# A change to a kernel

A Trainium2 kernel in raw Bass. Each change is traced through the code before it is run; then its result is given, and at the end why.

## The inputs

From the reference program:

~~~python
D_MODEL = 1024
BATCH = 1
SEQ = 2048
DEPTH = 1
DEC_BATCH = 8
DEC_SEQ = 8
PAST_LEN = 16384
PAGE_SIZE = 128
MIX_WIDTH = D_MODEL
CONV_WIDTH = MIX_WIDTH // 2
CONV_GROUPS = 8
CONV_K = 3
M_WIDTH = MIX_WIDTH - CONV_WIDTH
M_HEADS = 4
HEAD_DIM = M_WIDTH // M_HEADS
N_META = 16
CHUNK = 128
EPS = 1e-6
PROJ_SPLITS = [CONV_WIDTH, CONV_WIDTH, CONV_WIDTH, CONV_WIDTH,
               M_WIDTH, M_WIDTH, M_WIDTH, M_WIDTH, M_WIDTH,
               M_HEADS, M_HEADS]
PROJ_WIDTH = sum(PROJ_SPLITS)
kernel_name = 'hymba_conv_mlstm_decode_step'
_drawn_inputs = setup_inputs
def setup_inputs(seed: int = 0) -> dict:
    key = jax.random.key(seed)
    ks = jax.random.split(key, 16)
    f32 = jnp.float32
    return {
        'x_prompt': jax.random.normal(ks[0], (BATCH, SEQ, D_MODEL), f32),
        'x_sample': jax.random.normal(ks[1], (DEC_BATCH, DEC_SEQ, D_MODEL), f32),
        'state_conv': jax.random.normal(ks[2], (DEC_BATCH, CONV_K - 1, CONV_WIDTH), f32),
        'state_mlstm_c': 0.5 * jax.random.normal(ks[3], (DEC_BATCH, M_HEADS, HEAD_DIM, HEAD_DIM), f32),
        'state_mlstm_n': 0.5 * jax.random.normal(ks[4], (DEC_BATCH, M_HEADS, HEAD_DIM), f32),
        'state_mlstm_m': jax.random.normal(ks[5], (DEC_BATCH, M_HEADS), f32),
        'meta_tokens': jax.random.normal(ks[6], (N_META, D_MODEL), f32),
        'norm_gain': 1.0 + 0.05 * jax.random.normal(ks[7], (D_MODEL,), f32),
        'w_in': jax.random.normal(ks[8], (D_MODEL, PROJ_WIDTH), f32) * D_MODEL ** -0.5,
        'conv_w': jax.random.normal(ks[9], (CONV_K, CONV_WIDTH), f32) * CONV_K ** -0.5,
        'b_igate': 0.1 * jax.random.normal(ks[10], (M_HEADS,), f32),
        'b_fgate': jnp.linspace(3.0, 6.0, M_HEADS, dtype=f32) + 0.1 * jax.random.normal(ks[11], (M_HEADS,), f32),
        'mh_norm_gain': 1.0 + 0.05 * jax.random.normal(ks[12], (M_WIDTH,), f32),
        'w_out': jax.random.normal(ks[13], (MIX_WIDTH, D_MODEL), f32) * MIX_WIDTH ** -0.5,
        'final_norm_gain': 1.0 + 0.05 * jax.random.normal(ks[14], (D_MODEL,), f32),
    }
def setup_inputs(seed=0):
    import zlib
    import numpy as np
    out = dict(_drawn_inputs(seed))
    spreads = {}
    factors = {'meta_tokens': 2.695, 'mh_norm_gain': 5.424}
    for name, (base, spread) in spreads.items():
        noise = np.random.default_rng([zlib.crc32(name.encode()), seed]).standard_normal(out[name].shape)
        drawn = base * np.exp(spread * noise) if base else spread * noise
        out[name] = __import__('jax').numpy.asarray(drawn.astype(out[name].dtype))
    for name, factor in factors.items():
        out[name] = (out[name] * factor).astype(out[name].dtype)
    return out
~~~

## The kernel

This version passes the check below. Parts that the changes do not touch are left out, as marked.

~~~python
import concourse.bass as bass
from concourse import mybir
from contextlib import ExitStack
F32 = mybir.dt.float32
F16 = mybir.dt.float16
BF16 = mybir.dt.bfloat16
ALU = mybir.AluOpType
ACT = mybir.ActivationFunctionType
P = 128
D = 1024
KT = D // P
SEQ = 2048
META = 16
DB, DS = 8, 8
MIX = META + DB * DS
H = 4
CW = 512
NB, CH = 4, 4
BT = CH * P
NTOK = MIX + SEQ
EPS = 1e-6
# ... lines 22 to 24 left out
K, V, Q, GC, HC, GB, ZC, O, ZM = range(9)
NT = 9
TILE_COL = {GB: 0, GC: CW, HC: 2 * CW, ZC: 3 * CW, Q: 4 * CW, K: 5 * CW, V: 6 * CW, O: 7 * CW, ZM: 8 * CW}
IG_COL, FG_COL = 9 * CW, 9 * CW + H
GR = 32 + H
DV1 = P + 1
STAGES = 3
XBUF = 3
SEGS = [(0, META)] + [(META + DS * i, DS) for i in range(DB)]
# ... lines 34 to 41 stand in the diff
    names = []
    for t in range(NT):
        names += [("mix", t)] if b == 0 else []
        names += {V: [] if first and b == 0 else ["hT"], Q: ["kT"], GC: ["vT"]}.get(t, [])
        names += [("x", r) for r in X_HALF.get(t, ()) + X_END.get(t, ())] if first else []
    return names
# ... lines 48 to 57 stand in the diff
    start = before + sum(len(uses(x, True)) for x in range(NB - 1))
    if first:
        return before + sum(len(uses(x, True)) for x in range(b)) + uses(b, True).index(name)
# ... lines 61 to 66 left out
def t1(g, b, name, first):
    return ordinal(t1_uses, T1_PRO, g, b, name, first)
def tok0(b):
    return MIX + BT * b
# ... lines 71 to 74 left out
        self.eng, self.sem, self.per_turn, self.n, self.base, self.last = eng, sem, per_turn, 0, 0, None
    def did(self, instruction):
        instruction.then_inc(self.sem, 1)
        self.n += 1
        self.last = (self.sem, self.base + self.n)
    def mark(self, instruction, sem, value):
        self.last = (sem, value)
# ... lines 82 to 91 left out
        self.start, self.base, self.last = self.n, (g - 1) * self.per_turn, None
    def leave(self, turns):
        assert self.n - self.start == self.per_turn, (self.sem, self.n - self.start, self.per_turn)
        self.base, self.last = (turns - 1) * self.per_turn, None
def build(nc, x_prompt, x_sample, state_conv, state_c, state_n, state_m, meta, norm_gain, w_in, conv_w,
# ... lines 97 to 99 left out
    with ctx:
# ... lines 101 to 103 left out
        def sem(name):
            return ctx.enter_context(nc.semaphore(name))
        xTh, xTl = sb("xTh", [P, KT, NTOK], F16), sb("xTl", [P, KT, NTOK], F16)
        Wh, Wl = sb("Wh", [P, NT, KT, P], F16), sb("Wl", [P, NT, KT, P], F16)
        Wgh, Wgl = sb("Wgh", [P, KT, GR], F16), sb("Wgl", [P, KT, GR], F16)
        rows = sb("rows", [P, NTOK])
        cols = sb("cols", [P, 1 + NB * CH, 3, H])
# ... lines 111 to 115 left out
        wgst = sb("wgst", [P, KT, 2 * H])
# ... lines 117 to 120 left out
        ident, ones = sb("ident", [P, P]), sb("ones", [P, P])
        identb, maskb = sb("identb", [P, P], BF16), sb("maskb", [P, P], BF16)
        mixmask = sb("mixmask", [MIX, MIX], BF16)
        segind = sb("segind", [MIX, DB])
        selh, seln = sb("selh", [P, H]), sb("seln", [P, H])
        gain, cwt, mhg = sb("gain", [P, KT]), sb("cwt", [P, H, 3]), sb("mhg", [P, H])
        biasg, halves = sb("biasg", [GR, 1]), sb("halves", [P, CH])
        gwork = sb("gwork", [64 + GR, BT])
        grow, trr = gwork[0:GR, :], gwork[64:64 + GR, :]
        gt, lf = fgain[0:H, 0:BT], fgain[0:H, BT:2 * BT]
        mst = sb("mst", [H, NB * CH + 2])
        sm0, smn = sb("sm0", [H, DB]), sb("smn", [H, DB])
        rl, drl = sb("rl", [H, DB]), sb("drl", [H, DB * H])
        rb, rbm = sb("rb", [68, BT]), sb("rbm", [68, MIX])
        kf, vf, qf = sb("kf", [P, BT]), sb("vf", [P, BT]), sb("qf", [P, BT])
        v1 = sb("v1", [P, CH, DV1])
# ... lines 137 to 147 left out
        um = sb("um", [P, META + 2 + DB * (DS + 2)])
        dpm, kwm, hnm = sb("dpm", [MIX, MIX]), sb("kwm", [MIX, P]), sb("hnm", [MIX, P])
        v1m, v1x = sb("v1m", [MIX, DV1]), sb("v1x", [MIX, DB, DV1])
        qm = sb("qm", [P, DB * (MIX + DS)])
# ... lines 152 to 157 left out
        ssx, msx, rsx = sb("ssx", [P, 17]), sb("msx", [P, 17]), sb("rsx", [P, 17])
        bank = [ctx.enter_context(nc.psum_tensor(f"bank{i}", [P, BT], F32)) for i in range(8)]
        PB, T0, T1, A, S, N = bank[0:2], bank[2], bank[3], bank[4], bank[5], bank[6:8]
        OUT = [bank[0:2], bank[4:6]]
# ... lines 162 to 168 stand in the diff
        tile_done, p_free = sem("tile_done"), [sem("p0_free"), sem("p1_free")]
        t0_full, t0_free, t1_full, t1_free = sem("t0_full"), sem("t0_free"), sem("t1_full"), sem("t1_free")
        a_full, a_free, s_full, s_free = sem("a_full"), sem("a_free"), sem("s_full"), sem("s_free")
        e_full, e_ready, n_full, n_free = sem("e_full"), sem("e_ready"), sem("n_full"), sem("n_free")
        gate_rows, g_abs, g_exp, g_ln, rows_ready, cols_ready = (
            sem(n) for n in ("gate_rows", "g_abs", "g_exp", "g_ln", "rows_ready", "cols_ready"))
        rb_ready, q_scaled, gc_used = sem("rb_ready"), sem("q_scaled"), sem("gc_used")
        tanh_zc, tanh_zm, g_done = sem("tanh_zc"), sem("tanh_zm"), sem("g_done")
        rec_ready, h_sq, h_ms, h_rs = sem("rec_ready"), sem("h_sq"), sem("h_ms"), sem("h_rs")
# ... lines 178 to 180 left out
        mx_exp, mx_q, mx_tanh_zc, mx_tanh_zm, mx_gc_used, mx_g = (
            sem(n) for n in ("mx_exp", "mx_q", "mx_tanh_zc", "mx_tanh_zm", "mx_gc_used", "mx_g"))
        mx_rec, mx_sq, mx_ms, mx_rs, mx_yc, mx_yc_high, mx_yc_low, mx_ym_high, mx_ym_low = (
            sem(n) for n in ("mx_rec", "mx_sq", "mx_ms", "mx_rs", "mx_yc", "mx_yc_high", "mx_yc_low",
                             "mx_ym_high", "mx_ym_low"))
        mx_out_c, mx_out_m, mx_v, mx_v_wide, mx_n, mx_states, cs_out = (
            sem(n) for n in ("mx_out_c", "mx_out_m", "mx_v", "mx_v_wide", "mx_n", "mx_states", "cs_out"))
        cn_meta, cn_out, dve_step, act_step, pool_step, out_sem = (
            sem(n) for n in ("cn_meta", "cn_out", "dve_step", "act_step", "pool_step", "out_sem"))
        wo_high, wo_low, finals = sem("wo_high"), sem("wo_low"), sem("finals")
# ... lines 191 to 197 stand in the diff
            return ap[:, META:MIX].rearrange("p (b t) -> p b t", t=DS)
        def wide(ap, n):
# ... lines 200 to 205 left out
        def load_w(queue, g, t):
            src = w_in[:, bass.ds(g * P + TILE_COL[t], P)].rearrange("(k p) c -> p k c", p=P)
            queue.dma_start(wst[t % STAGES][:, :, :], src).then_inc(w_in_s[t % STAGES], 16)
        def load_states(queue, g):
            src = state_c[:, bass.ds(g, 1), :, :].rearrange("b h d v -> d (b h) v")
            queue.dma_start(cs[:, :, 0:P], src).then_inc(cs_in, 16)
        block = ctx.enter_context(nc.Block())
        @block.sync
        def _(sp):
            def load_x(unit):
                s = unit % XBUF
                if unit >= XBUF:
                    sp.wait_ge(t0_full, t0_after_x(unit - XBUF))
                if unit == 0:
                    sp.dma_start(xs[0][0:META, :], meta).then_inc(x_in[0], 16)
                    sp.dma_start(xs[0][META:MIX, :], x_sample.rearrange("b t d -> (b t) d")).then_inc(x_in[0], 16)
                else:
                    r = (unit - 1) * P
                    sp.dma_start(xs[s][:, :], x_prompt[0, r:r + P, :]).then_inc(x_in[s], 16)
            def t0_after_x(unit):
                if unit <= CH:
                    return 2 * unit + 2
# ... lines 228 to 259 stand in the diff
                    sp.wait_ge(w_low, NT * H - STAGES + t + 1)
                else:
                    sp.wait_ge(wo_low, t - STAGES + 1)
                sp.dma_start(wst[t % STAGES][:, :, :],
                             w_out[:, t * P:(t + 1) * P].rearrange("(k p) c -> p k c", p=P)).then_inc(w_in_s[t % STAGES], 16)
            def load_y(slot, tok, n):
                for k in range(KT):
                    sp.dma_start(ybuf[slot][:, k, :, 0:n], y_mid[k, :, :, bass.ds(tok, n)]).then_inc(y_in[slot], 16)
            sp.dma_start(fgain[:, :], final_gain.rearrange("(o d) -> o d", o=1).broadcast_to([P, D])).then_inc(fg_in, 16)
# ... lines 269 to 286 left out
        def _(pool):
            made = [0]
            def step(ins):
                ins.then_inc(pool_step, 1)
                made[0] += 1
                pool.wait_ge(pool_step, made[0])
            pool.memset(biasg[:, :], 0.0).then_inc(bias_clear, 1)
            pool.wait_ge(bias_clear, 1)
            step(pool.memset(ident[:, :], 0.0))
# ... lines 296 to 332 stand in the diff
                dst = y_mid[bass.ds(g + H * part, 1), :, :, tok0(b):tok0(b) + BT].rearrange("k p s t -> p (k s) t")
                pool.dma_start(dst, yst[:, part, :, :]).then_inc(out, 16)
            def store_mixed(g, part):
                done, out = ((mx_yc_low, mx_out_c), (mx_ym_low, mx_out_m))[part]
                pool.wait_ge(done, g + 1)
                dst = y_mid[bass.ds(g + H * part, 1), :, :, 0:MIX].rearrange("k p s t -> p (k s) t")
                pool.dma_start(dst, ystm[:, part, :, :]).then_inc(out, 16)
            def pool_block(g, b, first):
# ... lines 341 to 354 stand in the diff
                    dst = c_s[:, bass.ds(g, 1), :, :].rearrange("b h d v -> d (b h) v")
# ... lines 356 to 358 left out
                pool.tensor_tensor(hrs[:, :], hms[:, :], halves[:, :], ALU.pow).then_inc(h_rs, 1)
                if b == 0:
                    store_mixed(g, 1)
# ... lines 362 to 369 stand in the diff
                pool_block(g - 1, NB - 1, False)
# ... lines 371 to 374 left out
            def b_tile(tile, n, c, dst):
                pool.wait_ge(b_ms, tile + 1)
                pool.tensor_tensor(rsx[0:n, c:c + 1], msx[0:n, c:c + 1], halves[0:n, 0:1], ALU.pow).then_inc(b_rs, 1)
# ... lines 378 to 397 left out
        def _(pe):
# ... lines 399 to 410 left out
            def x_round(unit, r, count):
                n = MIX if unit == 0 else P
                pe.wait_ge(x_scaled, unit + 1)
                use_t0(count)
                for k in range(4):
                    last = nc.tensor.transpose(T0[:, k * n:k * n + n], xs[unit % XBUF][0:n, (4 * r + k) * P:(4 * r + k + 1) * P],
                                               ident[0:n, 0:n])
                last.then_inc(t0_full, 1)
            def gates(rounds, tok, n, count):
                pe.wait_ge(x_low, rounds)
                use_t1(count)
                split_product(T1[0:GR, 0:n], Wgh, Wgl, 0, KT, tok, n).then_inc(t1_full, 1)
            def columns(units, n, segs, count):
                pe.wait_ge(rows_ready, units)
                use_t1(count)
                for c in range(1 if n == MIX else CH):
                    nc.tensor.transpose(T1[0:min(n, P), c * 64:c * 64 + GR], trr[:, c * P:c * P + min(n, P)], ident[64:64 + GR, 64:64 + GR])
                mm(T1[:, 256:256 + segs * H], ones[0:H, :], drl[:, 0:segs * H], start=True, stop=True).then_inc(t1_full, 1)
# ... lines 429 to 433 left out
            def chunk(g, b, c, first):
# ... lines 435 to 452 left out
                mm(kv[:, 0:DV1], kw[:, c * P:(c + 1) * P], v1[:, c, :], start=True, stop=True).then_inc(full, 1)
            def at_half(g, b, t, first):
                n = nth(g, b)
                if t == V and not (first and b == 0):
# ... lines 457 to 462 stand in the diff
                if t == GC:
                    bank_, left = evacuations(g, b, V)
                    pe.wait_ge(p_free[bank_], left + 1)
                    transposed(vf, t0(g, b, "vT", first))
                if t == ZC:
                    chunk(g, b, 0, first)
                if t == O:
                    chunk(g, b, 2, first)
# ... lines 471 to 478 stand in the diff
                    pe.wait_ge(rb_ready, n + 1)
# ... lines 480 to 486 left out
                    mm(N[0][:, :], ones[64:64 + H, :], rb[64:64 + H, :], start=True, stop=True).then_inc(e_full, 1)
# ... lines 488 to 504 left out
                if b == 1 and t in (V, Q, GC):
                    i0, i1 = SAMPLE_ROUNDS[t - V]
                    pe.wait_ge(mx_v_wide, g + 1)
# ... lines 508 to 513 stand in the diff
                if t == Q:
                    use_t1(t1(g, b, "args", first))
                    mm(T1[0:MIX, 0:MIX], rows[0:GR, 0:MIX], rbm[0:GR, :], start=True, stop=False)
                    mm(T1[0:MIX, 0:MIX], identb[0:MIX, 0:MIX], mixmask[:, :], start=False, stop=True)
                    mm(T1[:, P:P + MIX], ones[64:64 + H, :], rbm[64:64 + H, :], start=True, stop=True).then_inc(t1_full, 1)
                if t == GC:
                    pe.wait_ge(t0_free, t0(g, b, ("mix", V), first) + 1)
# ... lines 521 to 540 left out
            def pe_block(g, b, first):
                for t in range(NT):
                    if b == 0:
                        pe.wait_ge(w_low, g * NT + (t + 1))
# ... lines 545 to 550 left out
                    split_product(out, Wh[:, t, :, :], Wl[:, t, :, :], 0, KT // 2, tok0(b), BT)
# ... lines 552 to 570 stand in the diff
                pe_block(g - 1, NB - 1, False)
# ... lines 572 to 603 left out
        def _(act):
            order = Order(act, act_step, ACT_TURN)
            did, mark, fn = order.did, order.mark, order.after(nc.scalar.activation)
            def x_square(unit):
                n, s = (MIX if unit == 0 else P), unit % XBUF
                loads = unit // XBUF + (2 if s == 0 else 1)
                act.wait_ge(x_in[s], 16 * loads)
                mark(fn(junk[0:n, :], xs[s][0:n, :], ACT.Square, accum_out=ssx[0:n, unit:unit + 1]).then_inc(x_sq, 1), x_sq, unit + 1)
            def x_high_part(unit, r, count):
                n, tok = (MIX, 0) if unit == 0 else (P, MIX + (unit - 1) * P)
                i = 2 * unit + r
# ... lines 615 to 625 stand in the diff
            def columns_part(first_chunk, chunks_, n, count):
                act.wait_ge(t1_full, count + 1)
                src = T1[0:n, 0:64 * chunks_].rearrange("p (c k r) -> p c k r", k=2, r=32)[:, :, :, 0:H]
                for kind in range(2):
                    did(fn(cols[0:n, first_chunk:first_chunk + chunks_, kind, :], src[:, :, kind, :], ACT.Exp))
                if first_chunk == 0:
                    out = decs[:, :, :]
                else:
                    out = cols[:, first_chunk:first_chunk + chunks_, 2, :]
                k = DB if first_chunk == 0 else CH
                mark(fn(out, T1[:, 256:256 + k * H].rearrange("p (c h) -> p c h", h=H), ACT.Exp).then_inc(t1_free, 1), t1_free, count + 1)
            def split_w(g, t):
                act.wait_ge(w_in_s[t % STAGES], g * (16 * NT // STAGES) + 16 * (t // STAGES + 1))
                mark(fn(Wh[:, t, :, :], wst[t % STAGES][:, :, :], ACT.Copy, scale=WS).then_inc(w_high, 1), w_high, g * NT + (t + 1))
            def copy(out, src, scale):
                return fn(out, src, ACT.Copy, scale=scale)
            def mixed_start(g, b, t, first):
                count = t0(g, b, ("mix", t), first)
# ... lines 644 to 669 left out
            def at_half(g, b, t, first):
                if t == V and not (first and b == 0):
                    heads_high(g, b, t0(g, b, "hT", first))
                if t == GC:
                    act.wait_ge(t0_full, t0(g, b, "vT", first) + 1)
                    mark(fn(v1[:, :, 0:P], chunks(T0[:, :]), ACT.Copy).then_inc(t0_free, 1), t0_free, t0(g, b, "vT", first) + 1)
# ... lines 676 to 683 stand in the diff
                src, free = PB[i][:, :], p_free[i]
                if t in (HC, GB):
                    return
                act.wait_ge(tile_done, n * NT + (t + 1))
                if t == K:
                    mark(copy(kf[:, :], src, SK / WS).then_inc(free, 1), free, left + 1)
                if t == V:
                    mark(copy(vf[:, :], src, 1 / WS).then_inc(free, 1), free, left + 1)
# ... lines 692 to 705 left out
            def at_end(g, b, t, first):
# ... lines 707 to 736 left out
                if t == ZM and b == 0:
                    act.wait_ge(t1_free, t1(g, b, "hT", first) + 1)
# ... lines 739 to 748 stand in the diff
                        split_w(0, t + STAGES)
            def act_block(g, b, first, following):
                if following == "weights":
                    act.wait_ge(w_low, (g + 1) * NT - 1)
# ... lines 753 to 756 left out
                for t in range(NT):
# ... lines 758 to 762 left out
                    if following == "weights":
                        act.wait_ge(tile_done, nth(g, b) * NT + (t + 1))
                        split_w(g + 1, t)
                        if t < NT - 2:
                            act.wait_ge(w_low, (g + 1) * NT + t)
                            load_w(act, g + 1, t + 2)
# ... lines 769 to 793 stand in the diff
                order.enter(g)
# ... lines 795 to 808 left out
        def _(dve):
            order = Order(dve, dve_step, DVE_TURN)
            did, mark = order.did, order.mark
            tt, ts, stt, scan, copy, reciprocal, memset = (order.after(op) for op in (
                nc.vector.tensor_tensor, nc.vector.tensor_scalar, nc.vector.scalar_tensor_tensor,
                nc.vector.tensor_tensor_scan, nc.vector.tensor_copy, nc.vector.reciprocal, nc.vector.memset))
            def pick(out, src):
# ... lines 816 to 823 stand in the diff
                unit, r = divmod(i, 2)
                n, tok = (MIX, 0) if unit == 0 else (P, MIX + (unit - 1) * P)
                dve.wait_ge(x_high, i + 1)
                mark(tt(xTl[:, 4 * r:4 * r + 4, tok:tok + n], xtmp[i % 2][:, 0:4 * n].rearrange("p (k t) -> p k t", k=4),
                   xTh[:, 4 * r:4 * r + 4, tok:tok + n], ALU.subtract).then_inc(x_low, 1), x_low, i + 1)
            def x_gain(unit, r, count0):
                n, i = (MIX if unit == 0 else P), 2 * unit + r
# ... lines 831 to 840 stand in the diff
                for at, length, _ in segs:
                    sl = slice(at, at + length)
                    did(scan(bcum[:, sl], ones[0:H, 0:length], lf[:, sl], 0.0, ALU.mult, ALU.add))
                a = rows[0:H, tok:tok + n]
# ... lines 845 to 869 left out
            def block_segs(b):
                c0 = 1 + CH * b
                return [(P * c, P, (mst[:, c0 + c:c0 + c + 1], mst[:, c0 + c + 1:c0 + c + 2])) for c in range(CH)]
            def split_w(g, t):
                dve.wait_ge(w_high, g * NT + (t + 1))
                mark(stt(Wl[:, t, :, :], wst[t % STAGES][:, :, :], WS, Wh[:, t, :, :], ALU.mult, ALU.subtract).then_inc(w_low, 1), w_low, g * NT + (t + 1))
            def conv(out, w, g, tap):
                did(ts(out, tap(0), cwt[:, bass.ds(g, 1), 0], None, ALU.mult))
                for j in (1, 2):
                    did(stt(out, tap(j), cwt[:, bass.ds(g, 1), j], out, ALU.mult, ALU.add))
# ... lines 880 to 886 stand in the diff
                    dve.wait_ge(t0_full, at + 1)
                    dve.wait_ge(t0_free, t0(g, b, ("mix", GC), first) + 1)
# ... lines 889 to 893 left out
                    mark(pick(states, useg[:, :, DS:DS + 2]).then_inc(mx_gc_used, 1), mx_gc_used, g + 1)
# ... lines 895 to 922 left out
            def update(g, b, c):
# ... lines 924 to 926 left out
                mark(stt(cn[:, :], cn[:, :], sel[:, c, 2:3], kv[:, 0:DV1], ALU.mult, ALU.add).then_inc(free, 1), free, n * 3 + (2 + c // 2))
            def at_half(g, b, t, first):
                n = nth(g, b)
# ... lines 930 to 935 stand in the diff
                    if b == 0:
# ... lines 937 to 940 left out
                if t == O:
                    dve.wait_ge(s_free, n * 3 + 2)
                    update(g, b, 2)
                if first:
# ... lines 945 to 952 stand in the diff
                src, free = PB[i][:, :], p_free[i]
                if t == HC:
                    if b:
                        did(copy(u[:, 0:2], u[:, BT:BT + 2]))
                    dve.wait_ge(tile_done, n * NT + (t + 1))
# ... lines 958 to 977 left out
                if t == ZM:
                    j, before = evacuations(g, b, O)
                    dve.wait_ge(p_free[j], before + 1)
                    did(ts(to[:, :], to[:, :], 1.0, mhg[:, bass.ds(g, 1)], ALU.add, ALU.mult))
                    dve.wait_ge(tanh_zm, n + 1)
                    mark(stt(zs[:, :], tz[:, :], 1.0, src, ALU.add, ALU.mult).then_inc(free, 1), free, left + 1)
                    dve.wait_ge(free, left + 1)
# ... lines 985 to 990 stand in the diff
                dve.wait_ge(rows_ready, b + 2)
                did(pick(sel[:, :, :], cols[:, 1 + CH * b:1 + CH * (b + 1), :, bass.ds(g, 1)]
                                          .rearrange("p c k o -> p c (k o)")))
                if b == 0:
                    did(pick(selm[:, :], cols[0:MIX, 0, 0:2, bass.ds(g, 1)].rearrange("p k o -> p (k o)")))
                    did(pick(dselm[:, :], decs[:, :, bass.ds(g, 1)].rearrange("p k o -> p (k o)")))
                    right_factors(g, rbm, 0, MIX)
                mark(right_factors(g, rb, tok0(b), BT).then_inc(rb_ready, 1), rb_ready, n + 1)
            def right_factors(g, out, tok, n):
                one = bass.ds(g, 1)
                k = -(-n // P)
                ts(out[0:H, :].rearrange("p (c t) -> p c t", c=k), ones[0:H, 0:n // k].unsqueeze(1).broadcast_to([H, k, n // k]),
                   selh[0:H, one], None, ALU.mult)
                ts(out[32:GR, :], rows[64:64 + H, tok:tok + n], seln[64:64 + H, one], None, ALU.mult)
# ... lines 1005 to 1011 stand in the diff
                    mark(tt(eh[:, :], eh[:, :], qf[:, :], ALU.mult).then_inc(q_scaled, 1), q_scaled, n + 1)
                if t == GC:
# ... lines 1014 to 1045 left out
                if b == 1 and t in (V, Q, GC):
# ... lines 1047 to 1054 left out
                            did(ins)
                    if t == GC:
# ... lines 1057 to 1067 stand in the diff
                if t == Q:
                    dve.wait_ge(t1_free, t1(g, b, "args", first) + 1)
                    mark(tt(qdiag, samples(ehm), samples(qfm), ALU.mult).then_inc(mx_q, 1), mx_q, g + 1)
                if t == GC:
# ... lines 1072 to 1074 left out
                    mark(copy(v1m[:, 0:P], T1[0:MIX, P:2 * P]).then_inc(t1_free, 1), t1_free, at + 1)
# ... lines 1076 to 1102 left out
            def dve_block(g, b, first, following):
                for t in range(NT):
# ... lines 1105 to 1111 left out
                    if following == "output weights" and t < KT:
                        dve.wait_ge(wo_high, t + 1)
                        mark(stt(Wol[:, :, t * P:(t + 1) * P], wst[t % STAGES][:, :, :], WS, Woh[:, :, t * P:(t + 1) * P],
# ... lines 1115 to 1147 stand in the diff
                order.enter(g)
                dve_block(g - 1, NB - 1, False, "weights")
# ... lines 1150 to 1192 left out
~~~

## The check

Each version is built for the chip and then run in the instruction-level simulator with its race detector on. The run must end, and the outputs must be finite and agree with the reference within bounds. A version can fail by a data race, a semaphore race, a deadlock, NaN or inf, wrong values, a read of memory that it has not written, or a refusal by the build. The simulator fills memory that was never written with NaN and refuses most reads of bytes that still belong to an earlier tile.

## Change 1, to the kernel above

~~~diff
--- before.py
+++ after.py
@@ -34,8 +34,9 @@
 SAMPLE_ROUNDS = [(0, 3), (3, 6), (6, 8)]
 T0_PRO = 2 + 2 * CH
 T1_PRO = 4
-X_HALF = {HC: (1,), GB: (3,), ZC: (5, 6)}
-X_END = {GC: (0,), HC: (2,), GB: (4,), ZC: (7,)}
+X_HALF = {HC: (3,), GB: (5,), ZC: (7,)}
+X_END = {V: (0,), Q: (1,), GC: (2,), HC: (4,), GB: (6,)}
+X_SQUARE = {K: 0, Q: 1, GC: 2, HC: 3}
 DVE_TURN = 63
 ACT_TURN = 13
 def t0_uses(b, first):
@@ -48,10 +49,9 @@
 def t1_uses(b, first):
     names = []
     for t in range(NT):
-        names += ["gates"] if first and t == O else []
         names += {Q: ["args"], GC: ["kv"], HC: ["score"], GB: ["num"], O: ["hT"]}.get(t, []) if b == 0 else []
         names += [("state", t - V)] if b == 1 and t in (V, Q, GC) else []
-        names += ["cols"] if first and t == ZM else []
+        names += {ZC: ["gates"], ZM: ["cols"]}.get(t, []) if first else []
     return names
 def ordinal(uses, before, g, b, name, first):
     turn = sum(len(uses(x, False)) for x in range(NB))
@@ -162,7 +162,7 @@
         par_in, par2_in, gate_in, fg_in, cs_in = (sem(n) for n in ("par_in", "par2_in", "gate_in", "fg_in", "cs_in"))
         x_in = [sem(f"x_in{i}") for i in range(XBUF)]
         w_in_s = [sem(f"w_in{i}") for i in range(STAGES)]
-        const, const2, bias_clear = sem("const"), sem("const2"), sem("bias_clear")
+        const, rows_const, const2, bias_clear = (sem(n) for n in ("const", "rows_const", "const2", "bias_clear"))
         w_high, w_low, g_high, g_low = sem("w_high"), sem("w_low"), sem("g_high"), sem("g_low")
         x_sq, x_ms, x_rs, x_scaled = sem("x_sq"), sem("x_ms"), sem("x_rs"), sem("x_scaled")
         x_high, x_low = sem("x_high"), sem("x_low")
@@ -191,7 +191,6 @@
         y_in, r_in, b_store = ([sem(f"{n}{i}") for i in range(2)] for n in ("y_in", "r_in", "b_store"))
         b_full, b_free, b_sum, b_sq, b_ms, b_rs, b_out = (
             sem(n) for n in ("b_full", "b_free", "b_sum", "b_sq", "b_ms", "b_rs", "b_out"))
-        CONSTS, CONSTS2 = 1, 1
         useg = um[:, META + 2:].rearrange("p (b t) -> p b t", t=DS + 2)
         qdiag = qm[:, :].rearrange("p (b t) -> p b t", t=MIX + DS)[:, :, META:META + DS]
         def samples(ap):
@@ -228,32 +227,27 @@
                 b, c = divmod(unit - 1 - CH, CH)
                 return t0(0, b, ("x", 2 * c + 1), True) + 1
             load_x(0)
-            sp.dma_start(gain[:, :], norm_gain.rearrange("(k p) -> p k", p=P)).then_inc(par_in, 16)
-            sp.wait_ge(bias_clear, 1)
-            sp.dma_start(biasg[0:H, :], b_fgate.rearrange("(h o) -> h o", o=1)).then_inc(par_in, 16)
-            sp.dma_start(biasg[32:GR, :], b_igate.rearrange("(h o) -> h o", o=1)).then_inc(par_in, 16)
-            sp.dma_start(sm0[:, :], state_m.rearrange("b h -> h b")).then_inc(par_in, 16)
-            sp.dma_start(mhg[:, :], mh_gain.rearrange("(h p) -> p h", p=P)).then_inc(par_in, 16)
-            sp.dma_start(wgst[:, :, :], w_in[:, IG_COL:IG_COL + 2 * H].rearrange("(k p) c -> p k c", p=P)).then_inc(gate_in, 16)
             load_x(1)
             load_x(2)
             load_w(sp, 0, 0)
+            load_x(3)
+            load_x(4)
             load_w(sp, 0, 1)
             load_w(sp, 0, 2)
-            load_x(3)
-            load_x(4)
+            for unit in range(1 + CH, 2 * CH):
+                load_x(unit)
             for j in range(3):
                 sp.dma_start(cwt[:, :, j], conv_w[j, :].rearrange("(h p) -> p h", p=P)).then_inc(par2_in, 16)
+            load_states(sp, 0)
+            sp.wait_ge(w_low, 1)
+            load_w(sp, 0, STAGES)
             sp.dma_start(nst[:, :, :].rearrange("p b h -> p (b h)"), state_n.rearrange("b h p -> p (b h)")).then_inc(par2_in, 16)
             for h in range(H):
                 sp.dma_start(cst[:, h, :], state_conv[:, :, h * P:(h + 1) * P].rearrange("b j p -> p (b j)")).then_inc(par2_in, 16)
-            load_states(sp, 0)
-            for t in range(STAGES, NT):
-                if t >= 2 * STAGES - 1:
-                    load_x(1 + CH + t - (2 * STAGES - 1))
+            for t in range(STAGES + 1, NT):
                 sp.wait_ge(w_low, t - STAGES + 1)
                 load_w(sp, 0, t)
-            for unit in range(1 + 2 * CH, 1 + CH * NB):
+            for unit in range(2 * CH, 1 + CH * NB):
                 load_x(unit)
             for t in range(KT):
                 if t < STAGES:
@@ -296,37 +290,45 @@
             step(pool.affine_select(out=ident[:, :], in_=ident[:, :], compare_op=ALU.not_equal, fill=1.0, base=0,
                                     pattern=[[-1, P]], channel_multiplier=1))
             step(pool.memset(halves[:, :], -0.5))
+            step(pool.memset(Wgh[:, :, :], 0.0))
+            pool.memset(Wgl[:, :, :], 0.0).then_inc(const, 1)
+            pool.wait_ge(const, 1)
+            def x_power(unit):
+                n = MIX if unit == 0 else P
+                pool.wait_ge(x_sq, unit + 1)
+                pool.tensor_scalar(msx[0:n, unit:unit + 1], ssx[0:n, unit:unit + 1], 1.0 / D, EPS, ALU.mult, ALU.add).then_inc(x_ms, 1)
+                pool.wait_ge(x_ms, unit + 1)
+                pool.tensor_tensor(rsx[0:n, unit:unit + 1], msx[0:n, unit:unit + 1], halves[0:n, 0:1], ALU.pow).then_inc(x_rs, 1)
+            x_power(0)
+            x_power(1)
             step(pool.memset(ones[:, :], 1.0))
-            step(pool.memset(Wgh[:, :, :], 0.0))
-            step(pool.memset(Wgl[:, :, :], 0.0))
             step(pool.memset(trr, 0.0))
             step(pool.memset(mst[:, :], 0.0))
             step(pool.memset(rows[0:32, :], 0.0))
             step(pool.memset(rows[32:GR, :], 1.0))
-            pool.memset(rb[:, :], 0.0).then_inc(const, 1)
-            pool.wait_ge(const, 1)
-            step(pool.memset(qm[:, :], 0.0))
+            pool.memset(rb[:, :], 0.0).then_inc(rows_const, 1)
+            pool.wait_ge(rows_const, 1)
+            x_power(2)
             step(pool.memset(maskb[:, :], 0.0))
             step(pool.affine_select(out=maskb[:, :], in_=maskb[:, :], compare_op=ALU.is_ge, fill=NEG, base=0,
                                     pattern=[[1, P]], channel_multiplier=-1))
             step(pool.tensor_copy(mixmask[:, :], maskb[0:MIX, 0:MIX]))
+            x_power(3)
+            step(pool.memset(v1[:, :, P:DV1], 1.0))
+            step(pool.memset(um[:, 0:2], 0.0))
+            step(pool.memset(v1m[:, P:DV1], 1.0))
+            step(pool.memset(rbm[:, :], 0.0))
+            x_power(4)
+            step(pool.memset(qm[:, :], 0.0))
             for at, n in SEGS[1:]:
                 step(pool.affine_select(out=mixmask[:, at:at + n], in_=mixmask[:, at:at + n], compare_op=ALU.is_ge,
                                         fill=NEG, base=-at, pattern=[[0, n]], channel_multiplier=1))
             step(pool.memset(segind[:, :], 1.0))
             step(pool.affine_select(out=segind[:, :], in_=segind[:, :], compare_op=ALU.is_ge, fill=0.0, base=-META,
                                     pattern=[[-DS, DB]], channel_multiplier=1))
-            step(pool.affine_select(out=segind[:, :], in_=segind[:, :], compare_op=ALU.is_ge, fill=0.0, base=META + DS - 1,
-                                    pattern=[[DS, DB]], channel_multiplier=-1))
-            step(pool.memset(v1[:, :, P:DV1], 1.0))
-            step(pool.memset(um[:, 0:2], 0.0))
-            step(pool.memset(v1m[:, P:DV1], 1.0))
-            pool.memset(rbm[:, :], 0.0).then_inc(const2, 1)
+            pool.affine_select(out=segind[:, :], in_=segind[:, :], compare_op=ALU.is_ge, fill=0.0, base=META + DS - 1,
+                               pattern=[[DS, DB]], channel_multiplier=-1).then_inc(const2, 1)
             pool.wait_ge(const2, 1)
-            def x_power(unit):
-                pool.wait_ge(x_ms, unit + 1)
-                n = MIX if unit == 0 else P
-                pool.tensor_tensor(rsx[0:n, unit:unit + 1], msx[0:n, unit:unit + 1], halves[0:n, 0:1], ALU.pow).then_inc(x_rs, 1)
             def store_y(g, b, part):
                 done, out = ((yc_low, y_out_c), (ym_low, y_out_m))[part]
                 pool.wait_ge(done, nth(g, b) + 1)
@@ -341,14 +343,11 @@
                 if not (first and b == 0):
                     store_y(g if b else g - 1, b - 1 if b else NB - 1, 1)
                 if first:
-                    for c in range(CH - 1):
+                    for c in range(CH):
                         x_power(1 + CH * (b + 1) + c)
                 if b == 0:
                     pool.wait_ge(mx_ms, g + 1)
                     pool.tensor_tensor(hm[:, 4:5], hm[:, 3:4], halves[0:MIX, 0:1], ALU.pow).then_inc(mx_rs, 1)
-                if first:
-                    x_power(1 + CH * (b + 1) + CH - 1)
-                if b == 0:
                     store_mixed(g, 0)
                 if b == 1:
                     pool.wait_ge(mx_states, g + 1)
@@ -362,8 +361,6 @@
                 if b == NB - 1:
                     pool.wait_ge(s_free, nth(g, b) * 3 + 3)
                     pool.dma_start(c_p[0, bass.ds(g, 1), :, :].rearrange("h d v -> d (h v)"), cn[:, 0:P]).then_inc(cn_out, 16)
-            for unit in range(1 + CH):
-                x_power(unit)
             for b in range(NB - 1):
                 pool_block(0, b, True)
             with pool.Fori(1, H) as g:
@@ -457,6 +454,9 @@
                     pe.wait_ge(n_free, n)
                     transposed(eh, t0(g, b, "hT", first))
                 if t == Q:
+                    if first and b == 0:
+                        pe.wait_ge(const2, 1)
+                        columns(2, BT, CH, T1_PRO - 1)
                     bank_, left = evacuations(g, b, K)
                     pe.wait_ge(p_free[bank_], left + 1)
                     transposed(kf, t0(g, b, "kT", first))
@@ -471,8 +471,6 @@
                 if first:
                     for r in X_HALF.get(t, ()):
                         x_round(1 + CH * (b + 1) + r // 2, r % 2, t0(g, b, ("x", r), first))
-                    if t == O:
-                        gates(2 + 2 * CH * (b + 2), tok0(b + 1), BT, t1(g, b, "gates", first))
             def at_end(g, b, t, first):
                 n = nth(g, b)
                 if t == Q:
@@ -508,6 +506,8 @@
                     use_t1(t1(g, b, ("state", t - V), first))
                     mm(T1[:, 0:(i1 - i0) * DV1], kwm[:, :], v1x[:, i0:i1, :].rearrange("p b v -> p (b v)"),
                        start=True, stop=True).then_inc(t1_full, 1)
+                if first and t == ZC:
+                    gates(2 + 2 * CH * (b + 2), tok0(b + 1), BT, t1(g, b, "gates", first))
                 if first and t == ZM:
                     columns(b + 3, BT, CH, t1(g, b, "cols", first))
             def mixed_end(g, b, t, first):
@@ -552,19 +552,17 @@
                     at_half(g, b, t, first)
                     split_product(out, Wh[:, t, :, :], Wl[:, t, :, :], KT // 2, KT, tok0(b), BT).then_inc(tile_done, 1)
                     at_end(g, b, t, first)
-            pe.wait_ge(const, CONSTS)
-            for r in range(2):
-                x_round(0, r, r)
-            for c in range(CH):
-                x_round(1 + c, 0, 2 * c + 2)
-                x_round(1 + c, 1, 2 * c + 3)
-                if c == 0:
+            pe.wait_ge(const, 1)
+            for unit in range(1 + CH):
+                x_round(unit, 0, 2 * unit)
+                x_round(unit, 1, 2 * unit + 1)
+                if unit == 1:
                     pe.wait_ge(g_low, 1)
                     gates(2, 0, MIX, 0)
-            columns(1, MIX, DB, 1)
+                if unit == CH - 1:
+                    pe.wait_ge(rows_const, 1)
+                    columns(1, MIX, DB, 1)
             gates(2 + 2 * CH, MIX, BT, 2)
-            columns(2, BT, CH, 3)
-            pe.wait_ge(const2, CONSTS2)
             for b in range(NB - 1):
                 pe_block(0, b, True)
             with pe.Fori(1, H) as g:
@@ -615,11 +613,12 @@
                 act.wait_ge(t0_free, count + 1)
                 mark(fn(xTh[:, 4 * r:4 * r + 4, tok:tok + n], xtmp[i % 2][:, 0:4 * n].rearrange("p (k t) -> p k t", k=4),
                    ACT.Copy).then_inc(x_high, 1), x_high, i + 1)
-            def gate_part(unit, n, count):
+            def gate_logits(unit, n, count):
                 act.wait_ge(t1_full, count + 1)
                 if unit:
                     act.wait_ge(rows_ready, unit)
                 mark(fn(grow[:, 0:n], T1[0:GR, 0:n], ACT.Identity, bias=biasg[:, :], scale=1.0 / WS).then_inc(t1_free, 1), t1_free, count + 1)
+            def gate_logs(unit, n):
                 act.wait_ge(g_abs, unit + 1)
                 mark(fn(gt[:, 0:n], gt[:, 0:n], ACT.Exp).then_inc(g_exp, 1), g_exp, unit + 1)
                 mark(fn(gt[:, 0:n], gt[:, 0:n], ACT.Ln, bias=1.0).then_inc(g_ln, 1), g_ln, unit + 1)
@@ -676,8 +675,10 @@
                 if first:
                     for r in X_HALF.get(t, ()):
                         x_high_part(1 + CH * (b + 1) + r // 2, r % 2, t0(g, b, ("x", r), first))
-                    if t == O:
-                        gate_part(b + 2, BT, t1(g, b, "gates", first))
+                    if b == 0 and t == Q:
+                        columns_part(1, CH, P, T1_PRO - 1)
+                    if t in X_SQUARE:
+                        x_square(1 + CH * (b + 1) + X_SQUARE[t])
             def evacuate(g, b, t):
                 n = nth(g, b)
                 i, left = evacuations(g, b, t)
@@ -739,10 +740,11 @@
                     act.wait_ge(mx_out_m, g * 16)
                     mark(fn(ystm[:, 1, 0, :], ymm[:, :], ACT.Copy).then_inc(mx_ym_high, 1), mx_ym_high, g + 1)
                 if first:
-                    if t in (Q, GC, HC, GB):
-                        x_square(1 + CH * (b + 1) + (Q, GC, HC, GB).index(t))
                     for r in X_END.get(t, ()):
                         x_high_part(1 + CH * (b + 1) + r // 2, r % 2, t0(g, b, ("x", r), first))
+                    if t == ZC:
+                        gate_logits(b + 2, BT, t1(g, b, "gates", first))
+                        gate_logs(b + 2, BT)
                     if t == ZM:
                         columns_part(1 + CH * (b + 1), CH, P, t1(g, b, "cols", first))
                     if b == 0 and t < NT - STAGES:
@@ -769,25 +771,41 @@
                     if following == "output weights" and t < KT:
                         act.wait_ge(w_in_s[t % STAGES], 16 * (NT * H // STAGES + t // STAGES + 1))
                         mark(fn(Woh[:, :, t * P:(t + 1) * P], wst[t % STAGES][:, :, :], ACT.Copy, scale=WS).then_inc(wo_high, 1), wo_high, t + 1)
-            act.wait_ge(par_in, 16 * 5)
-            act.wait_ge(const, CONSTS)
+            act.dma_start(gain[:, :], norm_gain.rearrange("(k p) -> p k", p=P)).then_inc(par_in, 16)
+            act.dma_start(wgst[:, :, :], w_in[:, IG_COL:IG_COL + 2 * H].rearrange("(k p) c -> p k c", p=P)).then_inc(gate_in, 16)
+            act.wait_ge(bias_clear, 1)
+            act.dma_start(biasg[0:H, :], b_fgate.rearrange("(h o) -> h o", o=1)).then_inc(par_in, 16)
+            act.dma_start(biasg[32:GR, :], b_igate.rearrange("(h o) -> h o", o=1)).then_inc(par_in, 16)
+            act.dma_start(sm0[:, :], state_m.rearrange("b h -> h b")).then_inc(par_in, 16)
+            act.dma_start(mhg[:, :], mh_gain.rearrange("(h p) -> p h", p=P)).then_inc(par_in, 16)
             x_square(0)
+            x_square(1)
+            act.wait_ge(const, 1)
             act.wait_ge(gate_in, 16)
             did(fn(Wgh[:, :, 0:H], wgst[:, :, H:2 * H], ACT.Copy, scale=WS))
             mark(fn(Wgh[:, :, 32:GR], wgst[:, :, 0:H], ACT.Copy, scale=WS).then_inc(g_high, 1), g_high, 1)
-            for r in range(2):
-                x_high_part(0, r, r)
-            for c in range(CH):
-                x_square(1 + c)
-                if c == 1:
-                    gate_part(0, MIX, 0)
-                if c < STAGES:
-                    split_w(0, c)
-                for r in range(2):
-                    x_high_part(1 + c, r, 2 + 2 * c + r)
+            act.wait_ge(par_in, 16 * 5)
+            x_high_part(0, 0, 0)
+            x_high_part(0, 1, 1)
+            gate_logits(0, MIX, 0)
+            x_square(2)
+            x_high_part(1, 0, 2)
+            x_high_part(1, 1, 3)
+            gate_logs(0, MIX)
+            x_square(3)
+            x_high_part(2, 0, 4)
+            x_high_part(2, 1, 5)
+            split_w(0, 0)
+            x_square(4)
+            x_high_part(3, 0, 6)
+            x_high_part(3, 1, 7)
             columns_part(0, 1, MIX, 1)
-            gate_part(1, BT, 2)
-            columns_part(1, CH, P, 3)
+            x_high_part(4, 0, 8)
+            x_high_part(4, 1, 9)
+            split_w(0, 1)
+            gate_logits(1, BT, 2)
+            gate_logs(1, BT)
+            split_w(0, 2)
             for b in range(NB - 1):
                 act_block(0, b, True, None)
             with act.Fori(1, H) as g:
@@ -816,8 +834,6 @@
                 return ts(out, src, 1.0, None, ALU.mult)
             def x_prepare(unit):
                 n, s = (MIX if unit == 0 else P), unit % XBUF
-                dve.wait_ge(x_sq, unit + 1)
-                mark(ts(msx[0:n, unit:unit + 1], ssx[0:n, unit:unit + 1], 1.0 / D, EPS, ALU.mult, ALU.add).then_inc(x_ms, 1), x_ms, unit + 1)
                 dve.wait_ge(x_rs, unit + 1)
                 mark(ts(xs[s][0:n, :], xs[s][0:n, :], rsx[0:n, unit:unit + 1], None, ALU.mult).then_inc(x_scaled, 1), x_scaled, unit + 1)
             def x_low_part(i):
@@ -831,10 +847,12 @@
                 dve.wait_ge(t0_full, count0 + 1)
                 mark(tt(xtmp[i % 2][:, 0:4 * n].rearrange("p (k t) -> p k t", k=4), T0[:, 0:4 * n].rearrange("p (k t) -> p k t", k=4),
                    wide(gain[:, 4 * r:4 * r + 4], n), ALU.mult).then_inc(t0_free, 1), t0_free, count0 + 1)
-            def gate_part(unit, tok, n, segs):
+            def gate_abs(unit, n):
                 dve.wait_ge(t1_free, GATE_COUNTS[unit] + 1)
                 f, t = grow[0:H, 0:n], gt[:, 0:n]
                 mark(stt(t, f, -1.0, f, ALU.mult, ALU.min).then_inc(g_abs, 1), g_abs, unit + 1)
+            def gate_rows_of(unit, tok, n, segs):
+                f, t = grow[0:H, 0:n], gt[:, 0:n]
                 dve.wait_ge(g_ln, unit + 1)
                 did(stt(lf[:, 0:n], f, 0.0, t, ALU.min, ALU.subtract))
                 did(copy(t, grow[32:GR, 0:n]))
@@ -880,7 +898,9 @@
             def mixed_start(g, b, t, first):
                 at = t0(g, b, ("mix", t), first)
                 src = T0[:, 0:MIX]
-                if t == K:
+                if t == GC:
+                    if first:
+                        dve.wait_ge(par2_in, 16 * 8)
                     tt_ = pick(cs[:, :, P], nst[:, :, bass.ds(g, 1)].rearrange("p b o -> p (b o)"))
                     mark(tt_.then_inc(mx_n, 1), mx_n, g + 1)
                 if t == HC:
@@ -930,6 +950,8 @@
                 if t == V and not (first and b == 0):
                     heads_out(g, b, t0(g, b, "hT", first))
                 if t == Q:
+                    if first and b == 0:
+                        select(g, b, first)
                     dve.wait_ge(t0_full, t0(g, b, "kT", first) + 1)
                     mark(tt(chunks(kw[:, :]), chunks(T0[:, :]), wide(sel[:, :, 1], P), ALU.mult).then_inc(t0_free, 1), t0_free, t0(g, b, "kT", first) + 1)
                 if t == ZC:
@@ -945,8 +967,6 @@
                     for r in X_HALF.get(t, ()):
                         x_gain(1 + CH * (b + 1) + r // 2, r % 2, t0(g, b, ("x", r), first))
                         x_low_part(2 * (1 + CH * (b + 1)) + r)
-                    if t == O:
-                        gate_part(b + 2, tok0(b + 1), BT, block_segs(b + 1))
             def evacuate(g, b, t):
                 n = nth(g, b)
                 i, left = evacuations(g, b, t)
@@ -985,6 +1005,8 @@
                     mark(stt(G[:, :], to[:, :], 0.25 / WS, zs[:, :], ALU.mult, ALU.mult).then_inc(g_done, 1), g_done, n + 1)
             def select(g, b, first):
                 n = nth(g, b)
+                if first and b == 0:
+                    dve.wait_ge(const2, 1)
                 if first or b == NB - 1:
                     dve.wait_ge(t1_free, COLS_COUNTS[b + 1] + 1)
                 dve.wait_ge(tile_done, n * NT + 1)
@@ -1005,7 +1027,7 @@
                 return ts(out[64:64 + H, :], rows[96:96 + H, tok:tok + n], selh[96:96 + H, one], None, ALU.mult)
             def at_end(g, b, t, first):
                 n = nth(g, b)
-                if t == K:
+                if t == K and not (first and b == 0):
                     select(g, b, first)
                 if t == Q:
                     dve.wait_ge(e_ready, n + 1)
@@ -1057,11 +1079,14 @@
                         dve.wait_ge(t1_free, at + 1)
                         mark(pick(nst[:, :, bass.ds(g, 1)].rearrange("p b o -> p (b o)"), cs[:, :, P]).then_inc(mx_states, 1), mx_states, g + 1)
                 if first:
-                    if t in (Q, GC, HC, GB):
-                        x_prepare(1 + CH * (b + 1) + (Q, GC, HC, GB).index(t))
+                    if t in X_SQUARE:
+                        x_prepare(1 + CH * (b + 1) + X_SQUARE[t])
                     for r in X_END.get(t, ()):
                         x_gain(1 + CH * (b + 1) + r // 2, r % 2, t0(g, b, ("x", r), first))
                         x_low_part(2 * (1 + CH * (b + 1)) + r)
+                    if t == ZC:
+                        gate_abs(b + 2, BT)
+                        gate_rows_of(b + 2, tok0(b + 1), BT, block_segs(b + 1))
                     if b == 0 and t < NT - STAGES:
                         split_w(0, t + STAGES)
             def mixed_end(g, b, t, first):
@@ -1115,33 +1140,50 @@
                             ALU.mult, ALU.subtract).then_inc(wo_low, 1), wo_low, t + 1)
             GATE_COUNTS = [0, 2] + [t1(0, b, "gates", True) for b in range(NB - 1)]
             COLS_COUNTS = [1, 3] + [t1(0, b, "cols", True) for b in range(NB - 1)]
-            dve.wait_ge(const, CONSTS)
-            did(memset(selh[:, :], 0.0))
-            did(copy(identb[:, :], ident[:, :]))
-            for q in range(4):
-                did(copy(selh[32 * q:32 * q + H, :], ident[32 * q:32 * q + H, 32 * q:32 * q + H]))
-            did(ts(seln[:, :], selh[:, :], -1.0, None, ALU.mult))
+            dve.wait_ge(const, 1)
             dve.wait_ge(par_in, 16 * 5)
             x_prepare(0)
+            x_prepare(1)
+            x_gain(0, 0, 0)
+            x_gain(0, 1, 1)
+            x_low_part(0)
+            x_low_part(1)
             dve.wait_ge(g_high, 1)
             did(stt(Wgl[:, :, 0:H], wgst[:, :, H:2 * H], WS, Wgh[:, :, 0:H], ALU.mult, ALU.subtract))
             mark(stt(Wgl[:, :, 32:GR], wgst[:, :, 0:H], WS, Wgh[:, :, 32:GR], ALU.mult, ALU.subtract).then_inc(g_low, 1), g_low, 1)
-            for r in range(2):
-                x_gain(0, r, r)
-                x_low_part(r)
-            for c in range(CH):
-                x_prepare(1 + c)
-                if c == 1:
-                    gate_part(0, 0, MIX, [(0, META, (mst[:, 0:1], mst[:, 1:2]))] +
-                              [(at, n, (sm0[:, i:i + 1], None)) for i, (at, n) in enumerate(SEGS[1:])])
-                if c < STAGES:
-                    split_w(0, c)
-                for r in range(2):
-                    x_gain(1 + c, r, 2 + 2 * c + r)
-                    x_low_part(2 * (1 + c) + r)
-            gate_part(1, MIX, BT, block_segs(0))
-            dve.wait_ge(par2_in, 16 * 8)
-            dve.wait_ge(const2, CONSTS2)
+            x_gain(1, 0, 2)
+            x_gain(1, 1, 3)
+            x_low_part(2)
+            x_low_part(3)
+            x_prepare(2)
+            did(memset(selh[:, :], 0.0))
+            for q in range(4):
+                did(copy(selh[32 * q:32 * q + H, :], ident[32 * q:32 * q + H, 32 * q:32 * q + H]))
+            dve.wait_ge(rows_const, 1)
+            gate_abs(0, MIX)
+            x_gain(2, 0, 4)
+            x_gain(2, 1, 5)
+            x_low_part(4)
+            x_low_part(5)
+            x_prepare(3)
+            gate_rows_of(0, 0, MIX, [(0, META, (mst[:, 0:1], mst[:, 1:2]))] +
+                         [(at, n, (sm0[:, i:i + 1], None)) for i, (at, n) in enumerate(SEGS[1:])])
+            x_gain(3, 0, 6)
+            x_gain(3, 1, 7)
+            x_low_part(6)
+            x_low_part(7)
+            split_w(0, 0)
+            x_prepare(4)
+            x_gain(4, 0, 8)
+            x_gain(4, 1, 9)
+            x_low_part(8)
+            x_low_part(9)
+            split_w(0, 1)
+            gate_abs(1, BT)
+            did(copy(identb[:, :], ident[:, :]))
+            did(ts(seln[:, :], selh[:, :], -1.0, None, ALU.mult))
+            gate_rows_of(1, MIX, BT, block_segs(0))
+            split_w(0, 2)
             for b in range(NB - 1):
                 dve_block(0, b, True, None)
             with dve.Fori(1, H) as g:
~~~

### Trace

1. Hunks in order.
 - X_HALF, X_END and the new X_SQUARE re-time the x rounds (T0) and squares. `t1_uses` puts "gates" at ZC.
 - `rows_const` is added and CONSTS goes.
 - SP: parameter loads leave; x, w, cs and par2 loads are reordered.
 - Pool: memsets are reordered over const, rows_const and const2. `x_power` now also makes msx (x_sq → x_ms → x_rs). In `pool_block`, four x_powers follow `store_y`.
 - PE: `columns(2)` moves to Q's half of block 0, and `gates` to ZC's end. The prologue is regrouped.
 - ACT: gate_part is split, x_square moves to `at_half`, parameter DMAs move here, and the prologue is reordered.
 - DVE: x_prepare loses msx, gate_part is split, the nst pick moves to GC, `select` of the first block moves to Q's half, x_prepare follows X_SQUARE, and the prologue is reordered.

2. T0 order. For b=0 the x rounds come as V end 0, Q end 1, GC end 2, HC half 3, HC end 4, GB half 5, GB end 6, ZC half 7. `t0_uses` appends half then end per tile, which is the same order on PE, ACT and DVE. Unit 5 is prepared at K's end and first transposed at V's end. Unit 6 is prepared at Q's end and used at GC's end; unit 7 goes HC half to HC end as prepared at GC's end; unit 8 is prepared at HC's end and used at GB's end. Each prepare precedes its rounds.

3. T1 order. Prologue counts are gates 0, `columns(1)` 1, gates 2. `columns(2, BT, CH, T1_PRO - 1)` takes 3, in Q's half, before "args", the first use inside block 0, at count 4. ACT uses `columns_part(1, CH, P, T1_PRO - 1)`, and DVE's `select` waits t1_free for COLS_COUNTS[1]+1 = 4. The counts agree.

4. Parameters. par_in gets gain, two biasg halves, sm0 and mhg: 5 × 16 = 80, the value ACT and DVE wait for. The biasg loads still follow bias_clear. par2_in gets 3 + 1 + 4 = 8 loads, and DVE waits 128 at GC before reading nst. Does anything read cwt earlier? The printed conv runs on HC's data, after GC. Closed as far as printed.

5. Constants. `const` covers ident, halves, Wgh and Wgl: halves is read by Pool, ident by PE, and Wgh is written by ACT after `act.wait_ge(const, 1)`. ones, trr, mst and rows are under rows_const, which DVE awaits before `gate_abs(0, MIX)` and PE before `columns(1, MIX, DB, 1)`. maskb and mixmask are under const2, awaited by PE and by `select` in Q's half. DVE writes identb and seln before the right factors that rb_ready announces.

6. Prologue waits. Is ACT's `gate_logits(0, MIX, 0)` before `x_high_part(1, 0, 2)` a cycle? It needs t1_full 1, so PE's two rounds of unit 1, x_low 2 and g_low 1. Round 3 needs only DVE's `x_gain(1, 0, 2)`, which reuses xtmp[0] after x_low_part(0); g_low needs g_high, which ACT has already issued. No cycle. `gate_logs(0)` needs g_abs 1, which DVE gives after x_prepare(2); that needs x_sq 3, which ACT issued before. `gate_rows_of(0)` then meets g_ln 1. `columns(1)` after unit 3 has rows_ready 1. gates at count 2 waits x_low 10, and t1_free 3 from `gate_logits(1)` orders the reuse of trr after `columns(1)`.

7. SP. load_x(3) to load_x(7) wait t0_full 2, 4, 6, 8, 10, all prologue rounds. load_w(0, 3) waits w_low 1, and load_w(0, 8) waits w_low 6, which is DVE's split_w(0, 5) at Q's end. Then load_x(8) waits t0 ("x", 1), Q's end, before ACT's x_square(8) at HC's half. Unit 9 needs round ("x", 3), HC's half of block 0, before block 1. No cycle here.

8. Now Pool beside the earlier x_prepare. In block 0, `pool_block(0, 0, True)` skips store_y and runs x_power(5) to x_power(8) first, so DVE's x_prepare(5) at K's end gets x_rs 6.

9. Block 1 is different. Pool runs `if not (first and b == 0): store_y(g if b else g - 1, b - 1 if b else NB - 1, 1)` first, that is store_y(0, 0, 1). Its wait is `pool.wait_ge(done, nth(g, b) + 1)` with done = ym_low: ym_low ≥ 1. Only afterwards come x_power(9) to x_power(12). Pool's waits block in program order.

10. Who raises ym_low to 1? Part 1 of block 0 is the head output. It goes through "hT", which `t0_uses` lists at V for every block except the very first: PE `transposed(eh, ...)`, ACT `heads_high(...)`, DVE `heads_out(...)`, all under `if t == V and not (first and b == 0)`. So block 0's heads are transposed in V's half of block 1. The bodies of heads_high and heads_out are left out, but ym's high and low parts need that transposed tile, so ym_low cannot be raised earlier.

11. What does DVE do before V's half of block 1? At K's end, `if t in X_SQUARE: x_prepare(1 + CH * (b + 1) + X_SQUARE[t])` with b=1 and t=K gives x_prepare(9), whose wait is x_rs ≥ 10. x_rs stands at 9 after units 0 to 8. The tenth increment is x_power(9), which lies behind Pool's ym_low wait.

12. Hence DVE at K's end waits for Pool, Pool waits for ym_low ≥ 1, and its producer stands later on DVE, in V's half. Before the change the first x_prepare stood at Q's end, after V, so Pool passed store_y in time. Can ACT or PE break the loop? heads_high gives only the high part, and PE's next x round needs x_scaled 10 from the stuck DVE. Nothing else increments x_rs.

13. Remaining: each unit has one msx/ssx column, and the chain x_sq, x_ms, x_rs orders ACT's read of xs before DVE's scaling. No race appears.

14. Forecast: the prologue and block 0 complete. In block 1 Pool and DVE wait on each other on every schedule. The hidden body of heads_out is the only reservation. A hang comes first.

Verdict before the run: it deadlocks (chance of passing: 5 in 100).

### Result

The version deadlocked.

~~~text
DeadlockException: Deadlock detected!
simulate(): machine quiescent with 5 timeline(s) still parked — deadlock:
  Core 0: DVE waits for PL, PL waits for DVE.
  The program has branches, so an instruction said to be still to come may never run.
  Core 0: DVE is stuck at I-6103 (EventSemaphore, just before kernel.py:88): x_rs (Sem121) is 9 and must be >= 10. PL I-385 (TensorTensor, kernel.py:301) would add 1, but comes 2 instructions after I-381, where PL is stuck; 7 more instructions would add to it.
  Core 0: PL is stuck at I-381 (DMACopy, kernel.py:336): ym_low (Sem160) is 0 and must be >= 1. DVE I-6111 (TensorTensor, kernel.py:88) would add 1, but comes 5 instructions after I-6103, where DVE is stuck; 7 more instructions would add to it.
  Core 0: ACT is stuck at I-4576 (EventSemaphore, just before kernel.py:88): t0_free (Sem129) is 29 and must be >= 30. DVE I-6108 (TensorTensor, kernel.py:88) would add 1, but comes 3 instructions after I-6103, where DVE is stuck; 46 more instructions would add to it.
  Core 0: PE is stuck at I-1440 (EventSemaphore, just before kernel.py:413): x_scaled (Sem122) is 9 and must be >= 10. DVE I-6104 (TensorScalarPtr, kernel.py:88) would add 1, but comes 1 instruction after I-6103, where DVE is stuck; 7 more instructions would add to it.
  Core 0: SP is stuck at I-99 (DMACopy, kernel.py:223): t0_full (Sem128) is 30 and must be >= 33. PE I-1444 (Matmult, kernel.py:413) would add 1, but comes 4 instructions after I-1440, where PE is stuck; 45 more instructions would add to it.
~~~

## Trying a fix

Steps 9 to 12 found this cycle: DVE's x_rs wait for 10 is x_prepare(9) at K's end, and PL's ym_low wait for 1 is store_y(0, 0, 1). The ACT, PE and SP waits follow. The repair must issue only x_power(9) before that store.

~~~diff
--- before.py
+++ after.py
@@ -341,8 +341,10 @@
                 pool.dma_start(dst, ystm[:, part, :, :]).then_inc(out, 16)
             def pool_block(g, b, first):
+                if first:
+                    x_power(1 + CH * (b + 1))
                 if not (first and b == 0):
                     store_y(g if b else g - 1, b - 1 if b else NB - 1, 1)
                 if first:
-                    for c in range(CH):
+                    for c in range(1, CH):
                         x_power(1 + CH * (b + 1) + c)
                 if b == 0:
~~~

x_power(9) needs only ACT's x_square(9) in K's half, so x_rs reaches 10 and DVE goes on to V's half, where ym_low rises before x_prepare(10) at Q's end. The same order serves x_power(13) in block 2. Pool's totals stay equal and every unit has its own column. The risk is a second fault in blocks 1 to 3, or in a left-out body, that the deadlock hid. Chance of passing: 84 in 100.

The patched version passed the check.

The patched version passed the check, though it was not run on a chip. The patch cures the fault and keeps the early `x_square` and `x_prepare`. In blocks 1 and 2 the part 1 store now also comes behind x_power's wait for x_sq, which ACT raises in K's half, before the V's half that ym_low needs. The one moved call covers both blocks. "must issue only x_power(9) before that store" is too narrow: `x_power(13)` needs it too, and nothing in the printed lines bars the later units of each block from going first as well.

## Why change 1 failed

The deciding rule comes from the code and the message: a queue stopped at a wait does not reach its later increments. What protected these lines before the change was that block 1 first called `x_prepare` at Q's end, after V's half had let Pool pass its store. A chip would hang too: the Trainium skill's page on hangs names an unsatisfiable set of semaphore waits.

The trace in hindsight. Steps 9 to 12 decided it, and the message and the pass of the patched version bear them out. Step 2 is false in one place. It says "unit 7 goes HC half to HC end"; its rounds are 4 and 5, at HC's end and GB's half, since HC's half is round 3 of unit 6. The finding does not rest on it. Step 10 relied on the left-out heads_out body; the message settles that ym_low's producer stands later on DVE.

To carry over. When a consumer's wait moves earlier in one engine's loop, check what the producing engine waits for before the matching increment, in a later block as well as the first, where a guard skips that wait.
